# A change to a kernel

A Trainium2 kernel in raw Bass. Each change is traced through the code before it is run; then its result is given, and at the end why.

## The inputs

From the reference program:

~~~python
D_MODEL = 1024
BATCH = 1
SEQ = 128
DEPTH = 2
DEC_BATCH = 1
DEC_SEQ = 512
PAST_LEN = 128
GRID_W = 64
N_BRANCH = 3
BRANCH_W = D_MODEL // 2
HY_ORDER = 2
HY_WIDTH = BRANCH_W
HY_POS_BANDS = 16
HY_POS_DIM = 1 + 2 * HY_POS_BANDS
HY_FILT_HIDDEN = 64
HY_DECAY_TARGET = 1e-2
HY_FAST_DECAY = 0.3
HY_SLOW_DECAY = 1.5
NA_HEADS = 8
NA_HEAD_DIM = BRANCH_W // NA_HEADS
NA_WIN_ROWS = 8
NA_WIN_COLS = 16
DA_HEADS = 8
DA_HEAD_DIM = BRANCH_W // (2 * DA_HEADS)
DA_V_DIM = 2 * DA_HEAD_DIM
D_FF = -(-(8 * D_MODEL) // (3 * 256)) * 256
IN_W = 3 * HY_WIDTH + 3 * BRANCH_W + 3 * BRANCH_W + N_BRANCH * D_MODEL
ROPE_BASE = 10000.0
EPS = 1e-6
Q_BLOCK = 128
NEG_INF = -1e30
kernel_name = 'hybrid_diffusion_trunk_step'
~~~

The reference program's inputs, by name, type and shape:

~~~text
x_prompt: float32 [1, 128, 1024]
x_sample: float32 [1, 512, 1024]
cache_na_k: float32 [1, 2, 128, 8, 64]
cache_na_v: float32 [1, 2, 128, 8, 64]
cache_da_k: float32 [1, 2, 128, 8, 64]
cache_da_v: float32 [1, 2, 128, 8, 64]
c: float32 [1, 1024]
c_ctx: float32 [1024]
w_ada: float32 [2, 1024, 6144]
b_ada: float32 [2, 6144]
norm_mix: float32 [2, 1024]
norm_ffn: float32 [2, 1024]
w_in: float32 [2, 1024, 7680]
hy_conv_w: float32 [2, 3, 1536]
hy_conv_b: float32 [2, 1536]
hy_filt_w1: float32 [2, 33, 64]
hy_filt_b1: float32 [2, 64]
hy_filt_w2: float32 [2, 64, 64]
hy_filt_b2: float32 [2, 64]
hy_filt_w3: float32 [2, 64, 2048]
hy_filt_freq: float32 [2, 64]
hy_bias: float32 [2, 2, 512]
na_rpb: float32 [2, 8, 15, 31]
da_lambda: float32 [2, 4, 32]
da_subln: float32 [2, 64]
w_lift: float32 [2, 3, 512, 1024]
w_out: float32 [2, 1024, 1024]
w_ffn_in: float32 [2, 1024, 5632]
w_ffn_out: float32 [2, 2816, 1024]
norm_final: float32 [1024]
~~~

## The kernel

This version passes the check below. Parts that the changes do not touch are left out, as marked.

~~~python
import math
from contextlib import ExitStack
import numpy as np
import concourse.bass as bass
from concourse import mybir
F32 = mybir.dt.float32
F32R = mybir.dt.float32r
BF16 = mybir.dt.bfloat16
ALU = mybir.AluOpType
ACT = mybir.ActivationFunctionType
AX = mybir.AxisListType.X
DEPTH = 2
D = 1024
KD = D // 128
C = 128
L = 512
T = C + L
HALF = T // 2
NT = T // 128
BW = 512
KB = BW // 128
HEADS = 8
GW = 64
ROWS = L // GW
BLK = 16
DFF = 2816
KF = DFF // 128
KFH = KF // 2
FEAT = 33
HID = 64
EPS = 1e-6
NEG = -1e30
DA_SCALE = 32 ** -0.5
TW = T + 2
LAT0 = C + 1
N_UHY, N_NA, N_DA, N_MERGE, N_OUT = 12, 12, 12, 36, 8
N_FIN, N_FOUT = 2 * KFH, KFH
S_UHY = 0
S_NA = S_UHY + N_UHY
S_DA = S_NA + N_NA
S_MERGE = S_DA + N_DA
S_OUT = S_MERGE + N_MERGE
S_FFN = S_OUT + N_OUT
STRIPS = S_FFN + 2 * (N_FIN + N_FOUT)
N_ADA = 6 * KD
N_ADA1 = 2 * KD
ADA_SLOTS = 3
NA_BLOCKS = [[0, 1], [0, 1, 2], [1, 2, 3], [2, 3]]
NA_BIAS0 = [2, 1, 1, 0]
DA_SPANS = [((512, 640), (896, 1024)), ((0, 640), (896, 1536))]
MASK0 = [0, 2, 5, 8]
P_BADA, P_NMIX, P_NFFN, P_CW, P_CB, P_HB, P_END = 0, 48, 56, 64, 100, 112, 120
R_SUB, R_LAM, R_LI, R_END = 0, 64, 192, 194
W_LA, W_LB, W_CA, W_CB, W_EPS, W_M0, W_H0, W_END = 0, 1, 2, 3, 4, 5, 9, 11
def build(nc, a):
    ctx = ExitStack()
    with ctx:
        def sem(name):
            return ctx.enter_context(nc.semaphore(name))
        top = [-(-nc.sbuf_base // 32) * 32]
        def keep(name, shape, dt):
            size = int(np.prod(shape[1:])) * (2 if dt == BF16 else 4)
            t = nc.alloc_sbuf_tensor_at(name, list(shape), dt, offset=top[0])
            top[0] += -(-size // 32) * 32
            return t
        x = keep("x", [128, KD, T], F32)
        wraw = [keep(f"wraw{i}", [128, KD, 128], F32) for i in range(2)]
# ... lines 68 to 84 left out
        linv = keep("linv", [128, 16], F32)
        mods = keep("mods", [128, DEPTH, 2 * N_ADA1], F32)
        linvs = keep("linvs", [128, DEPTH, 16], F32)
        mx = keep("mx", [128, 4], F32)
# ... lines 89 to 96 left out
        def at(name, kib, shape, dt=F32):
            size = int(np.prod(shape[1:])) * (2 if dt == BF16 else 4)
            off = base + int(round(kib * 1024))
            assert off % 4 == 0 and off + size <= nc.sbuf_usable_end, (name, off + size)
            return nc.alloc_sbuf_tensor_at(name, list(shape), dt, offset=off)
        hhi = at("hhi", 0, [128, KD, T], F32R)
        hlo = at("hlo", 20, [128, KD, T], F32R)
        xin = at("xin", 0, [128, NT, D])
        hfull = at("hfull", 0, [128, NT, 4, BW])
        habs = at("habs", 40, [128, 2, 4, BW])
        heo = at("heo", 56, [128, NT, 2, BW])
        ctab = at("ctab", 76, [128, 4, L])
        stab = at("stab", 84, [128, 4, L])
# ... lines 110 to 112 left out
        csinv = at("csinv", 101, [128, C])
        decay = at("decay", 101.5, [128, NT, BW])
        hst = [at(f"hst{i}", 111.5 + 6 * i, [128, 3, BW]) for i in range(2)]
        feats = at("feats", 123.5, [FEAT, T])
        farg = at("farg", 126, [128, T])
        fk = at("fk", 128.5, [HID, T])
        habst = at("habst", 128.5, [128, BW])
        fw3 = at("fw3", 131, [128, 4, BW])
        fw1 = at("fw1", 139, [FEAT, HID])
        fw2 = at("fw2", 139.25, [HID, HID])
# ... lines 123 to 129 left out
        yhy_lo = at("yhy_lo", 40, [128, KB, T], F32R)
        zt = at("zt", 101.5, [128, NT, BW])
        yhy_hi = at("yhy_hi", 101.5, [128, KB, T], F32R)
        rawu = [at(f"rawu{i}", 111.5 + 2.625 * i, [128, TW + 2]) for i in range(2)]
        yr = [at(f"yr{i}", 116.75 + 4 * i, [128, 2, BW]) for i in range(2)]
        yt = at("yt", 124.75, [128, 4, BW])
        hld = [at(f"hld{i}", 132.75 + 6 * i, [128, 3, BW]) for i in range(2)]
        ztmp = [at(f"ztmp{i}", 144.75 + 2.625 * i, [128, TW]) for i in range(2)]
        naq = at("naq", 50.5, [128, KB, T])
        nak = at("nak", 60.5, [128, KB, T])
        yna_hi = at("yna_hi", 50.5, [128, KB, T], F32R)
        yna_lo = at("yna_lo", 60.5, [128, KB, T], F32R)
        nav = at("nav", 71, [128, NT, BW])
        nao = at("nao", 81, [128, NT, BW])
        nckt = at("nckt", 91, [128, BW])
        ncv = at("ncv", 93, [128, BW])
        nckT = at("nckT", 95, [128, KB, 128])
        nqz = [at(f"nqz{i}", 97 + i, [128, 2, 128]) for i in range(2)]
        bexp = at("bexp", 111.5, [128, HEADS, 5, 128])
        NRPB = 7 * 31 + 48
        rpbr = at("rpbr", 131.5, [128, HEADS, NRPB])
        nap = [at(f"nap{i}", 140 + 2 * i, [128, 512]) for i in range(2)]
        napt = [at(f"napt{i}", 144 + 2 * i, [128, 4, 128]) for i in range(2)]
        nkout = at("nkout", 148, [128, BW])
        nada = [at(f"nada{i}", 131.5 + 4 * i, [128, KD, 128]) for i in range(2)]
        daq = at("daq", 71, [128, KB, T])
        dak = at("dak", 81, [128, KB, T])
        yda_hi = at("yda_hi", 71, [128, KB, T], F32R)
        yda_lo = at("yda_lo", 81, [128, KB, T], F32R)
        dav = at("dav", 91, [128, NT, BW])
        dao = at("dao", 111.5, [128, NT, BW])
        dckt = at("dckt", 121.5, [128, BW])
        dcv = at("dcv", 123.5, [128, BW])
        dckT = at("dckT", 125.5, [128, KB, 128])
        dqz = [at(f"dqz{i}", 127.5 + 2 * i, [128, 4, 128]) for i in range(2)]
        dp1 = [at(f"dp1{i}", 133.5 + 5 * i, [128, 640]) for i in range(2)]
        dp2 = [at(f"dp2{i}", 136 + 5 * i, [128, 640]) for i in range(2)]
        dpt = [at(f"dpt{i}", 143.5 + 2.5 * i, [128, 5, 128]) for i in range(2)]
        dsw = at("dsw", 143.5, [128, L])
        draw = [at(f"draw{i}", 133.5 + 2.5 * i, [128, T]) for i in range(2)]
        dkout = at("dkout", 148.5, [128, BW])
        dosq = at("dosq", 125.5, [128, NT, BW])
        mghi = at("mghi", 111.5, [128, KD, T], F32R)
        mglo = at("mglo", 131.5, [128, KD, T], F32R)
# ... lines 174 to 181 left out
        PS = ctx.enter_context(nc.psum_tensor("PS", [128, 8, 512], F32))
        PSF = PS[:, :, :].rearrange("p b n -> p (b n)")
        spectra = nc.dram_tensor("spectra", [DEPTH, 2, NT, 128, 3, BW], F32, kind="Internal").ap()
        def pair(p):
            return PS[:, 2 * p:2 * p + 2, 0:HALF]
        def halves(ap):
            return ap.rearrange("p (h n) -> p h n", h=2)
        s_const = sem("consts_in")
        w_in = [sem(f"strip_in{i}") for i in range(2)]
# ... lines 191 to 209 left out
        s_hmm = sem("filter_sum")
        s_hev = sem("filter_kept")
        s_l1in = sem("filter_abs")
        s_l1 = sem("filter_l1")
        s_heo = sem("filter_even_odd")
        s_sp = sem("spectrum_sum")
        s_spev = sem("spectrum_kept")
        s_spout = [sem(f"spectrum_out{i}") for i in range(2)]
        s_mods = sem("mods_kept")
        s_layer_end = sem("layer_end")
        s_par = sem("params_in")
        s_tab = sem("tables_in")
        nada_in = [sem(f"late_ada_in{i}") for i in range(2)]
        nada_used = sem("late_ada_used")
        s_modr = sem("mod_ready")
        s_sq = sem("squares")
        s_ss = sem("square_sums")
        s_rt = sem("root")
        s_rs = sem("rstd_ready")
        s_t = sem("normed")
        s_hi = sem("h_hi")
        s_h = sem("h_ready")
        s_u = sem("uhy_sum")
        s_uraw = sem("uhy_raw")
        s_uconv = sem("uhy_conv")
# ... lines 235 to 270 left out
        s_dce = sem("da_turn_kept")
        s_dqz = sem("da_queries")
        s_lamv = sem("lambda_dots")
        s_lame = sem("lambda_exp")
        s_ds = sem("da_scores")
        s_dm = sem("da_max")
        s_dp = sem("da_probs")
        s_da = sem("da_diff")
        s_dt = sem("da_diff_turned")
        s_dpt = sem("da_pt_ready")
        s_dpv = sem("da_pv")
        s_do = sem("da_out_kept")
        s_dss = sem("da_square_sums")
# ... lines 284 to 309 left out
        layer_sems = range(s_layer_end.num, s_last.num + 1)
        def end_filters(eng, lay, clears=False):
            eng.drain().then_inc(s_filter_end, 1)
            if clears:
                eng.wait_ge(s_filter_end, 3)
                eng.sem_clear(filter_sems)
                eng.sem_inc(s_fcleared, 1)
            eng.wait_ge(s_fcleared, lay + 1)
        def end_layer(eng, lay, clears=False):
            eng.drain().then_inc(s_layer_end, 1)
            if clears:
                eng.wait_ge(s_layer_end, 3)
                eng.sem_clear(layer_sems)
                eng.sem_inc(s_cleared, 1)
            eng.wait_ge(s_cleared, lay + 1)
        block = ctx.enter_context(nc.Block())
        def grid(ap):
            return ap.rearrange("p (r b c) -> p b r c", r=ROWS, b=4)
        def rows_of(ap):
            return ap.rearrange("p (r c) -> p r c", c=BLK)
        def blocks_of(ap):
            return ap.rearrange("p (b r c) -> p b r c", b=4, c=BLK)
        @block.sync
        def _(sp):
# ... lines 334 to 342 left out
            with sp.Fori(0, DEPTH) as lay:
                for m in range(N_ADA1):
# ... lines 345 to 347 left out
                    sp.dma_start(ada[j][:, :, :].rearrange("p k n -> p (k n)"),
                                 a["w_ada"][lay, m]).then_inc(ada_in[j], 16)
                sp.wait_ge(s_fcleared, lay + 1)
                sp.sem_inc(s_sp_turn, 1)
# ... lines 352 to 359 left out
        def _(pool):
            pool.sem_inc(w_split, 2)
            with pool.Fori(0, DEPTH * STRIPS // 2) as i:
                for j in range(2):
                    pool.wait_ge(w_in[j], 16 * (i + 1))
                    pool.wait_ge(w_used, 2 * i + j + 2)
                    pool.sem_inc(s_turn, 1)
                    raw, hi, lo = (w[j][:, :, :].rearrange("p k n -> p (k n)") for w in (wraw, whi, wlo))
                    nc.gpsimd.tensor_scalar(hi, raw, 1.0, None, ALU.mult)
                    pool.drain()
                    nc.gpsimd.tensor_tensor(lo, raw, hi, ALU.subtract).then_inc(w_split, 1)
        @block.tensor
        def _(pe):
            pe.sem_inc(w_used, 2)
            def tiles_of(lay, idx, slot, work):
                pe.wait_ge(w_split, lay * STRIPS + idx + 3)
                for t, (kt, hi, lo, p, start, stop, done) in enumerate(work):
                    out = pair(p)
                    for m, (w, mv) in enumerate(((whi, hi), (whi, lo), (wlo, hi))):
                        for h in range(2):
                            ins = pe.matmul(out[:, h, :], w[slot][:, kt, :], mv[:, h * HALF:(h + 1) * HALF],
                                            start=start and m == 0, stop=stop and m == 2)
                            if t == m == h == 0:
                                ins.then_inc(w_used, 1)
                    if done is not None:
                        ins.then_inc(done, 1)
            def h_work(p, done):
                return [(k, hhi[:, k, :], hlo[:, k, :], p, k == 0, k == KD - 1,
                         done if k == KD - 1 else None) for k in range(KD)]
# ... lines 389 to 403 left out
            def norm_sums(waits):
                for k in range(KD):
                    pe.wait_ge(s_sq, waits + k + 1)
                    for h in range(2):
                        ins = pe.matmul(PS[:, h, 0:HALF], ones[:, :], sq[k % 2][:, h * HALF:(h + 1) * HALF],
                                        start=(k == 0), stop=(k == KD - 1))
                    ins.then_inc(s_ss, 1)
# ... lines 411 to 421 left out
            pe.wait_ge(s_table, 16 * 6)
            def ada_strip(lhs, ready, m, used):
                pe.wait_ge(*ready)
                for k in range(KD):
                    ins = pe.matmul(PS[:, 7, 2 * m:2 * m + 2], lhs[:, k, :], cs[:, k, :],
                                    start=(k == 0), stop=(k == KD - 1))
                ins.then_inc(used, 1)
            with pe.Fori(0, DEPTH) as lay:
                ada_n = [0]
                def ada_strips(n):
                    for _ in range(n):
                        m = ada_n[0]
                        if m == N_ADA1:
                            return
                        ada_n[0] += 1
                        j = m % ADA_SLOTS
                        ada_strip(ada[j], (ada_in[j], 16 * (m // ADA_SLOTS + 1)), m, ada_used)
# ... lines 439 to 451 left out
                for n in range(4 * NT):
# ... lines 453 to 455 left out
                    pe.matmul(PS[:, n % 4, :], farg[:, i * 128:(i + 1) * 128], fw3[:, q, :],
                              start=True, stop=True).then_inc(s_hmm, 1)
                    if n % 4 == 3:
                        ada_strips(1)
# ... lines 460 to 488 left out
            with pe.Fori(0, DEPTH) as lay:
# ... lines 490 to 501 left out
                for o in range(2):
# ... lines 503 to 517 left out
                    def forward(s, fc):
                        if s >= 2:
                            pe.wait_ge(s_y, 5 * o + s - 1)
                        for part, (lt, ct) in enumerate(((ctab, cctab), (stab, cstab))):
                            out = PS[:, 2 * (s % 2) + part, :]
                            if fc == 0:
                                ins = pe.matmul(out, ct[:, :], zt[:, 0, :], start=True, stop=True)
                            else:
                                for r in range(4):
                                    ins = pe.matmul(out, lt[:, r, (fc - 1) * 128:fc * 128], zt[:, 1 + r, :],
                                                    start=(r == 0), stop=(r == 3))
                        ins.then_inc(s_z, 1)
                    def inverse(s, fc):
                        pe.wait_ge(s_y, 5 * o + s + 1)
                        for c in range(KB):
                            for part, (lt, ct) in enumerate(((ctab, cctab), (sinv, csinv))):
# ... lines 534 to 537 left out
                                else:
                                    ins = pe.matmul(PS[:, 4 + c, :], w, lt[:, fc - 1, :],
                                                    start=(fc == 1 and part == 0), stop=(fc == 4 and part == 1))
                            if fc == 4:
                                ins.then_inc(s_inv, 1)
                        if fc == 0:
                            ins.then_inc(s_inv, 1)
                    for s, fc in enumerate(FC_ORDER):
                        forward(s, fc)
                        if s >= 1:
# ... lines 548 to 564 left out
                def na_scores(n):
                    qb, h = n // HEADS, n % HEADS
                    if n >= 2:
                        pe.wait_ge(s_np, n - 1)
                    pe.wait_ge(s_nqz, n // 2 + 1)
                    ch = h // 2
                    out = PS[:, n % 2, :]
                    q = nqz[n // 2 % 2][:, h % 2, :]
                    if qb == 0:
                        pe.matmul(out[:, 0:128], q, nak[:, ch, 0:C], start=True, stop=True).then_inc(s_ns, 1)
                        return
                    j = qb - 1
                    b0, nb = NA_BLOCKS[j][0], len(NA_BLOCKS[j])
                    lat0, cache0 = (128, 0) if j == 3 else (0, nb * 128)
                    lat = out[:, lat0:lat0 + nb * 128]
                    pe.matmul(lat, q, nak[:, ch, C + b0 * 128:C + (b0 + nb) * 128],
                              start=True, stop=False)
                    pe.matmul(lat, identb[:, :], maskb[:, MASK0[j]:MASK0[j] + nb, :], start=False, stop=True)
                    pe.matmul(out[:, cache0:cache0 + 128], q, nckT[:, ch, :],
                              start=True, stop=True).then_inc(s_ns, 1)
                def na_turn(n):
                    qb = n // HEADS
                    nk = 1 if qb == 0 else len(NA_BLOCKS[qb - 1]) + 1
                    pe.wait_ge(s_np, n + 1)
                    if n >= 2:
                        pe.wait_ge(s_npt, n - 1)
                    for i in range(nk):
                        ins = pe.transpose(PS[:, 2 + n % 2, i * 128:(i + 1) * 128],
                                           nap[n % 2][:, i * 128:(i + 1) * 128], ident[:, :])
                    ins.then_inc(s_nt, 1)
                def na_pv(n):
                    qb, h = n // HEADS, n % HEADS
                    pe.wait_ge(s_npt, n + 1)
                    if h == 0 and qb >= 2:
                        pe.wait_ge(s_no, qb - 1)
                    hc = slice(h * 64, (h + 1) * 64)
                    if qb == 0:
                        vs = [nav[:, 0, hc]]
                    else:
                        vs = [nav[:, 1 + b, hc] for b in NA_BLOCKS[qb - 1]]
                        vs = [ncv[:, hc]] + vs if qb == 4 else vs + [ncv[:, hc]]
                    for i, v in enumerate(vs):
                        ins = pe.matmul(PS[:, 4 + qb % 2, hc], napt[n % 2][:, i, :], v,
                                        start=(i == 0), stop=(i == len(vs) - 1))
                    ins.then_inc(s_npv, 1)
                na_scores(0)
                for n in range(40):
                    if n + 1 < 40:
                        na_scores(n + 1)
                    m = n - 2
                    if 0 <= m < N_ADA - N_ADA1:
                        ada_strip(nada[m % 2], (nada_in[m % 2], 16 * (m // 2 + 1)), m, nada_used)
                    na_turn(n)
                    if n >= 1:
                        na_pv(n - 1)
                na_pv(39)
                pe.wait_ge(s_modr, 2)
                for qb in range(NT):
                    pe.wait_ge(s_no, qb + 1)
                    if qb >= 2:
                        pe.wait_ge(s_yna, qb - 1)
                    for c in range(KB):
                        ins = pe.transpose(PS[:, 6 + qb % 2, c * 128:(c + 1) * 128],
                                           nao[:, qb, c * 128:(c + 1) * 128], ident[:, :])
# ... lines 629 to 633 left out
                        tiles_of(lay, S_DA + i * 4 + j, j % 2, h_work(j, s_dq))
                v_strips(lay, S_DA + 8, s_dv, (s_dqe, 12))
                pe.wait_ge(s_dcache, 32)
                for c in range(KB):
                    ins = pe.transpose(PS[:, 6, c * 128:(c + 1) * 128], dckt[:, c * 128:(c + 1) * 128], ident[:, :])
                ins.then_inc(s_dct, 1)
                pe.wait_ge(s_drope, 8)
                for c in range(KB):
                    ins = pe.transpose(PS[:, 7, c * 128:(c + 1) * 128], dak[:, c, 0:C], ident[:, :])
                ins.then_inc(s_dct, 1)
                pe.wait_ge(s_dve, 5)
                pe.wait_ge(s_dce, 2)
                def da_scores(n):
                    qb, ch = n // HEADS, n % HEADS // 2
                    pe.wait_ge(s_dqz, n // 2 + 1)
                    if n >= 2:
                        pe.wait_ge(s_dp, n - 1)
                    b = 3 * (n % 2)
                    q = [dqz[n // 2 % 2][:, 2 * (n % 2) + m, :] for m in range(2)]
                    for m in range(2):
                        ins = pe.matmul(PS[:, b + 1, 384 * m:384 * m + 128], q[m],
                                        dckT[:, ch, :] if qb else dak[:, ch, 0:C], start=True, stop=True)
                    if qb == 0:
                        ins.then_inc(s_ds, 2)
                        return
                    for m in range(2):
                        pe.matmul(PS[:, b + 2 * m, :], q[m], dak[:, ch, C:T], start=True, stop=True).then_inc(s_ds, 1)
                def da_turn(n):
                    pe.wait_ge(s_da, n + 1)
                    if n >= 1:
                        pe.wait_ge(s_dpt, n)
                    if n // HEADS:
                        for i in range(4):
                            pe.transpose(PS[:, 6, i * 128:(i + 1) * 128], dp1[n % 2][:, i * 128:(i + 1) * 128],
                                         ident[:, :])
                    if n >= 1:
                        pe.wait_ge(s_do, n)
                    pe.transpose(PS[:, 7, 0:128], dp1[n % 2][:, 512:640], ident[:, :]).then_inc(s_dt, 1)
                def da_pv(n):
                    qb, h = n // HEADS, n % HEADS
                    pe.wait_ge(s_dpt, n + 1)
                    hc = slice(h * 64, (h + 1) * 64)
                    vs = [(4, dav[:, 0, hc])] if qb == 0 else \
                        [(i, dav[:, 1 + i, hc]) for i in range(4)] + [(4, dcv[:, hc])]
                    for r, (i, v) in enumerate(vs):
                        ins = pe.matmul(PS[:, 7, 128:192], dpt[n % 2][:, i, :], v,
                                        start=(r == 0), stop=(r == len(vs) - 1))
                    ins.then_inc(s_dpv, 1)
                da_scores(0)
                for n in range(40):
                    if n + 1 < 40:
                        da_scores(n + 1)
                    if n >= 1:
                        da_pv(n - 1)
                    da_turn(n)
                da_pv(39)
                pe.wait_ge(s_don, 1)
                for qb in range(NT):
                    if qb >= 2:
                        pe.wait_ge(s_yda, qb - 1)
                    for c in range(KB):
                        ins = pe.transpose(PS[:, qb % 2, c * 128:(c + 1) * 128],
                                           dao[:, qb, c * 128:(c + 1) * 128], ident[:, :])
                    ins.then_inc(s_doT, 1)
                pe.wait_ge(s_yda, 5)
                ys = ((yhy_hi, yhy_lo), (yna_hi, yna_lo), (yda_hi, yda_lo))
                with pe.Fori(0, 2) as i:
                    for mp in range(2):
# ... lines 702 to 728 left out
                    def ffn_in(i, j, slot):
                        pe.wait_ge(s_gact, f * KFH + i * 2 + j + 1)
                        for u in range(2):
                            tiles_of(lay, s0 + (i * 2 + j) * 2 + u, (slot + u) % 2,
                                     h_work(2 * j + u, s_fi if u else None))
# ... lines 734 to 761 left out
        def _(act):
            A = nc.scalar.activation
            def norm_squares(waits, xwait):
                for k in range(KD):
                    if xwait is not None:
                        act.wait_ge(xwait[0], xwait[1] + k + 1)
                    if k >= 2:
                        act.wait_ge(s_ss, waits + k - 1)
                    A(sq[k % 2][:, :], x[:, k, :], ACT.Square).then_inc(s_sq, 1)
            def norm_root(waits):
                act.wait_ge(s_ss, waits + KD)
                A(halves(rstd[:, :]), PS[:, 0:2, 0:HALF], ACT.Sqrt, bias=wcol[:, W_EPS:W_EPS + 1],
                  scale=1.0 / D).then_inc(s_rt, 1)
            def norm_apply(waits, which):
                shift = 24 * which
                for k in range(KD):
                    act.wait_ge(s_t, waits + k + 1)
                    if k >= 2:
                        act.wait_ge(s_h, waits + k - 1)
                    for sgm, cols in enumerate((slice(0, C), slice(C, T))):
                        A(hf[k % 2][:, cols], tn[k % 2][:, cols], ACT.Identity,
                          bias=mod[:, shift + k, sgm:sgm + 1], scale=amod[:, which, k, sgm:sgm + 1])
                    act.drain()
                    A(hhi[:, k, :], hf[k % 2][:, :], ACT.Copy).then_inc(s_hi, 1)
# ... lines 786 to 825 left out
            with act.Fori(0, DEPTH) as lay:
# ... lines 827 to 853 left out
                for o in range(2):
                    def load_spectrum(s):
                        fc = FC_ORDER[s]
                        parts = 3 if fc < 2 else 2
                        u = 5 * o + s
                        if u >= 2:
                            act.wait_ge(s_y, u - 1)
                        act.dma_start(hld[u % 2][:, 0:parts, :], spectra[lay, o, fc, :, 0:parts, :]).then_inc(
                            s_hld[u % 2], 16)
# ... lines 863 to 869 left out
                    for c in range(KB):
                        if c >= 2:
                            act.wait_ge(s_zn, 4 * o + c - 1)
                        if o == 0 and c == 0:
                            act.wait_ge(s_uconv, 12)
                        A(ztmp[c % 2][:, 0:T + 1], uhy[:, c, 0:T + 1], ACT.Copy,
# ... lines 876 to 897 left out
                act.wait_ge(s_nct, 2)
                A(nkout[:, :], PS[:, 7, :], ACT.Copy).then_inc(s_nce, 1)
                act.wait_ge(s_nce, 2)
                act.dma_start(a["new_na_k"][lay], nkout[:, :]).then_inc(s_ko, 16)
                for n in range(40):
                    qb = n // HEADS
                    nk = 128 * (1 if qb == 0 else len(NA_BLOCKS[qb - 1]) + 1)
                    act.wait_ge(s_nm, n + 1)
                    if qb == 0 and n >= 2:
                        act.wait_ge(s_nt, n - 1)
                    src = PS[:, n % 2, 0:nk] if qb == 0 else nap[n % 2][:, 0:nk]
                    A(nap[n % 2][:, 0:nk], src, ACT.Exp, bias=nmx[:, n % 2:n % 2 + 1], scale=1.0,
                      accum_out=sums[:, 0, n:n + 1]).then_inc(s_np, 1)
                    if n < N_ADA - N_ADA1:
                        if n >= 2:
                            act.wait_ge(nada_used, n - 1)
                        act.dma_start(nada[n % 2][:, :, :].rearrange("p k n -> p (k n)"),
                                      a["w_ada"][lay, N_ADA1 + n]).then_inc(nada_in[n % 2], 16)
                for qb in range(NT):
                    act.wait_ge(s_noT, qb + 1)
                    src = PS[:, 6 + qb % 2, :]
                    A(yna_hi[:, :, qb * 128:(qb + 1) * 128], src.rearrange("p (c n) -> p c n", c=KB),
                      ACT.Copy).then_inc(s_nyhi, 1)
                act.wait_ge(s_yna, 5)
                act.wait_ge(s_ko, 16 * 2)
                act.dma_start(dckt[:, :], a["cache_da_k"][lay]).then_inc(s_dcache, 16)
                act.dma_start(dcv[:, :], a["cache_da_v"][lay]).then_inc(s_dcache, 16)
                act.wait_ge(s_lamv, 1)
                A(lamt[:, 66:68], lamt[:, 64:66], ACT.Exp).then_inc(s_lame, 1)
                for n in range(8):
# ... lines 928 to 936 left out
                act.wait_ge(s_dct, 1)
                A(dckT[:, :, :].rearrange("p c n -> p (c n)"), PS[:, 6, :], ACT.Copy).then_inc(s_dce, 1)
                act.wait_ge(s_dct, 2)
                A(dkout[:, :], PS[:, 7, :], ACT.Copy).then_inc(s_dce, 1)
                act.wait_ge(s_dce, 2)
                act.dma_start(a["new_da_k"][lay], dkout[:, :]).then_inc(s_ko, 16)
                def da_exp(n):
                    qb, b, q = n // HEADS, 3 * (n % 2), 2 * (n % 2)
                    act.wait_ge(s_dm, n + 1)
                    if n >= 2:
                        act.wait_ge(s_dt, n - 1)
                    (lo1, hi1), (lo2, hi2) = DA_SPANS[qb > 0]
                    A(dp1[n % 2][:, lo1:hi1], PSF[:, 512 * b + lo1:512 * b + hi1], ACT.Exp,
                      bias=nmx[:, q:q + 1], scale=DA_SCALE, accum_out=sum2[:, 2 * n:2 * n + 1])
                    A(dp2[n % 2][:, lo2 - 896:hi2 - 896], PSF[:, 512 * b + lo2:512 * b + hi2], ACT.Exp,
                      bias=nmx[:, q + 1:q + 2], scale=DA_SCALE,
                      accum_out=sum2[:, 2 * n + 1:2 * n + 2]).then_inc(s_dp, 1)
                def da_keep(n):
                    qb = n // HEADS
                    act.wait_ge(s_dt, n + 1)
                    if n >= 2:
                        act.wait_ge(s_dpv, n - 1)
                    lo = 0 if qb else 512
                    A(dpt[n % 2][:, :, :].rearrange("p i n -> p (i n)")[:, lo:640], PSF[:, 3072 + lo:3072 + 640],
                      ACT.Copy).then_inc(s_dpt, 1)
                da_exp(0)
                for n in range(40):
                    if n + 1 < 40:
                        da_exp(n + 1)
                    da_keep(n)
                act.wait_ge(s_dss, 1)
                A(ssq[:, :], ssq[:, :], ACT.Sqrt, bias=wcol[:, W_EPS:W_EPS + 1],
                  scale=1.0 / 64).then_inc(s_dsr, 1)
                for qb in range(NT):
                    act.wait_ge(s_doT, qb + 1)
                    A(yda_hi[:, :, qb * 128:(qb + 1) * 128], PS[:, qb % 2, :].rearrange("p (c n) -> p c n", c=KB),
                      ACT.Copy).then_inc(s_dyhi, 1)
                act.wait_ge(s_ko, 16 * 4)
                with act.Fori(0, 4) as i:
                    for b in range(3):
                        for m in range(2):
                            g = i * 6 + b * 2 + m
                            act.wait_ge(s_gate, g + 1)
# ... lines 980 to 990 left out
                    def ffn_act(i, j):
                        c = f * KFH + i * 2 + j
                        act.wait_ge(s_fi, c + 1)
                        act.wait_ge(s_gact, c + 1)
                        A(halves(silu[j][:, :]), pair(2 * j), ACT.Silu).then_inc(s_silu, 1)
                        act.wait_ge(s_gact, c + 3)
                        A(ahi[:, i * 2 + j, :], gact[j][:, :], ACT.Copy).then_inc(s_ahi, 1)
# ... lines 998 to 1005 left out
        def _(dve):
            V = nc.vector
# ... lines 1008 to 1011 left out
                def low(k):
                    dve.wait_ge(s_hi, waits + k + 1)
                    V.tensor_tensor(hlo[:, k, :], hf[k % 2][:, :], hhi[:, k, :], ALU.subtract).then_inc(s_h, 1)
# ... lines 1015 to 1032 left out
            with dve.Fori(0, DEPTH) as lay:
# ... lines 1034 to 1056 left out
                def even_odd(o):
                    for i in range(NT):
                        V.tensor_tensor(heo[:, i, 0, :], hfull[:, i, 2 * o, :], hfull[:, i, 2 * o + 1, :], ALU.add)
                        ins = V.tensor_tensor(heo[:, i, 1, :], hfull[:, i, 2 * o, :], hfull[:, i, 2 * o + 1, :],
                                              ALU.subtract)
                    ins.then_inc(s_heo, 1)
# ... lines 1063 to 1075 left out
                V.reciprocal(linvs[:, lay], PS[:, 6, 0:16])
                dve.wait_ge(ada_used, N_ADA1)
                V.tensor_copy(mods[:, lay], PS[:, 7, 0:2 * N_ADA1]).then_inc(s_mods, 1)
                end_filters(dve, lay, clears=True)
            def modulation(m0, m1, src):
                V.tensor_tensor(mod[:, m0:m1, :], src,
                                par[:, P_BADA + m0:P_BADA + m1].unsqueeze(2).broadcast_to([128, m1 - m0, 2]), ALU.add)
                dve.drain()
                w = m0 // N_ADA1
                g = par[:, P_NMIX + 8 * w:P_NMIX + 8 * w + 8].unsqueeze(2).broadcast_to([128, KD, 2])
                V.scalar_tensor_tensor(amod[:, w], mod[:, 24 * w + 8:24 * w + 16, :], 1.0, g,
                                       ALU.add, ALU.mult).then_inc(s_modr, 1)
            with dve.Fori(0, DEPTH) as lay:
# ... lines 1089 to 1160 left out
                def na_keep(n):
                    qb = n // HEADS
                    nk = 1 if qb == 0 else len(NA_BLOCKS[qb - 1]) + 1
                    dve.wait_ge(s_nt, n + 1)
                    if n >= 2:
                        dve.wait_ge(s_npv, n - 1)
                    V.tensor_copy(napt[n % 2][:, 0:nk, :].rearrange("p b n -> p (b n)"),
                                  PS[:, 2 + n % 2, 0:nk * 128]).then_inc(s_npt, 1)
                def na_out(qb):
                    dve.wait_ge(s_npv, 8 * qb + 8)
                    V.reciprocal(rsum[:, 0, 8 * qb:8 * qb + 8], sums[:, 0, 8 * qb:8 * qb + 8])
                    dve.drain()
                    V.tensor_tensor(nao[:, qb, :].rearrange("p (h d) -> p h d", h=HEADS),
                                    PS[:, 4 + qb % 2, :].rearrange("p (h d) -> p h d", h=HEADS),
                                    rsum[:, 0, 8 * qb:8 * qb + 8].unsqueeze(2).broadcast_to([128, HEADS, 64]),
                                    ALU.mult).then_inc(s_no, 1)
                def na_queries(u):
                    V.tensor_tensor(nqz[u % 2][:, :, :],
                                    naq[:, u % 4, u // 4 * 128:u // 4 * 128 + 128].unsqueeze(1).broadcast_to([128, 2, 128]),
                                    wcol[:, W_H0:W_H0 + 2].unsqueeze(2).broadcast_to([128, 2, 128]),
                                    ALU.mult).then_inc(s_nqz, 1)
# ... lines 1182 to 1184 left out
                for n in range(40):
                    na_max(n)
                    if n % 2 == 1 and n // 2 + 2 < 20:
                        na_queries(n // 2 + 2)
                    if n >= 1:
                        na_keep(n - 1)
                    if n >= 8 and n % 8 == 2:
                        na_out(n // 8 - 1)
                na_keep(39)
                na_out(4)
                dve.wait_ge(nada_used, N_ADA - N_ADA1)
                modulation(N_ADA1, N_ADA, PS[:, 7, 0:2 * (N_ADA - N_ADA1)].rearrange("p (m s) -> p m s", s=2))
                for qb in range(NT):
                    dve.wait_ge(s_nyhi, qb + 1)
# ... lines 1199 to 1210 left out
                for n in range(8):
                    dst, r = (daq, daq, daq, daq, dak, dak, dak, dak)[n], draw[n % 2]
                    dve.wait_ge(s_dqe, n + 1 + 4)
                    dve.drain()
# ... lines 1215 to 1220 left out
                    V.tensor_tensor(dst[:, n % 4, C:T], dst[:, n % 4, C:T], dsw[:, :], ALU.add).then_inc(s_drope, 1)
                def da_queries(u):
                    V.tensor_tensor(dqz[u % 2][:, :, :],
                                    daq[:, u % 4, u // 4 * 128:u // 4 * 128 + 128].unsqueeze(1).broadcast_to([128, 4, 128]),
                                    wcol[:, W_M0:W_M0 + 4].unsqueeze(2).broadcast_to([128, 4, 128]),
                                    ALU.mult).then_inc(s_dqz, 1)
                def da_max(n):
                    b, q = 3 * (n % 2), 2 * (n % 2)
                    for m, (lo, hi) in enumerate(DA_SPANS[n >= HEADS]):
                        dve.wait_ge(s_ds, 2 * n + m + 1)
                        V.tensor_reduce(mx[:, q + m:q + m + 1], PSF[:, 512 * b + lo:512 * b + hi], AX, ALU.max)
                    dve.drain()
                    V.tensor_scalar(nmx[:, q:q + 2], mx[:, q:q + 2], -DA_SCALE, None, ALU.mult).then_inc(s_dm, 1)
                def da_diff(n):
                    qb, c = n // HEADS, coef[:, n % 2:n % 2 + 1]
                    dve.wait_ge(s_dp, n + 1)
                    V.reciprocal(rsum2[:, 2 * n:2 * n + 2], sum2[:, 2 * n:2 * n + 2])
                    dve.drain()
                    V.scalar_tensor_tensor(c, sum2[:, 2 * n:2 * n + 1], rsum2[:, 2 * n + 1:2 * n + 2],
                                           lamt[:, 68:69], ALU.mult, ALU.mult)
                    dve.drain()
                    p1, p2 = dp1[n % 2], dp2[n % 2]
                    if qb:
                        V.scalar_tensor_tensor(p1[:, 0:512], p2[:, 128:640], c, p1[:, 0:512], ALU.mult, ALU.add)
                    V.scalar_tensor_tensor(p1[:, 512:640], p2[:, 0:128], c, p1[:, 512:640],
                                           ALU.mult, ALU.add).then_inc(s_da, 1)
                def da_out(n):
                    qb, h = n // HEADS, n % HEADS
                    dve.wait_ge(s_dpv, n + 1)
                    V.tensor_scalar(dao[:, qb, 64 * h:64 * h + 64], PS[:, 7, 128:192],
                                    rsum2[:, 2 * n:2 * n + 1], None, ALU.mult).then_inc(s_do, 1)
                dve.drain()
                da_queries(0)
                da_max(0)
                da_queries(1)
                for n in range(40):
                    da_diff(n)
                    if n + 1 < 40:
                        da_max(n + 1)
                    if n % 2 == 1 and n // 2 + 2 < 20:
                        da_queries(n // 2 + 2)
                    if n >= 1:
                        da_out(n - 1)
                da_out(39)
                dve.drain()
                V.tensor_tensor(dosq[:, :, :], dao[:, :, :], dao[:, :, :], ALU.mult)
                dve.drain()
                V.tensor_reduce(ssq[:, :], dosq[:, :, :].rearrange("p t (h d) -> p (t h) d", h=HEADS), AX,
                                ALU.add).then_inc(s_dss, 1)
                dve.wait_ge(s_dsr, 1)
                V.reciprocal(ssq[:, :], ssq[:, :])
                V.tensor_scalar(lamt[:, 0:64], rep[:, R_SUB:R_SUB + 64], rep[:, R_LI + 1:R_LI + 2], None, ALU.mult)
                dve.drain()
                o3 = dao[:, :, :].rearrange("p t (h d) -> p (t h) d", h=HEADS)
                V.tensor_tensor(o3, o3, ssq[:, :].unsqueeze(2).broadcast_to([128, 40, 64]), ALU.mult)
                dve.drain()
# ... lines 1277 to 1304 left out
                def add_to_x(m, p, gate, done):
                    p0, p1 = PS[:, 2 * p, :], PS[:, 2 * p + 1, :]
                    for src, cols, sgm in ((p0[:, 0:C], slice(0, C), 0), (p0[:, C:HALF], slice(C, HALF), 1),
                                           (p1[:, 0:HALF], slice(HALF, T), 1)):
                        ins = V.scalar_tensor_tensor(x[:, m, cols], src, mod[:, gate + m, sgm:sgm + 1],
                                                     x[:, m, cols], ALU.mult, ALU.add)
                    ins.then_inc(done, 1)
# ... lines 1312 to 1316 left out
                for f in range(2):
                    def ffn_mul(i, j):
                        c = f * KFH + i * 2 + j
                        dve.drain()
                        dve.wait_ge(s_silu, c + 1)
                        V.tensor_tensor(halves(gact[j][:, :]), halves(silu[j][:, :]), pair(2 * j + 1),
                                        ALU.mult).then_inc(s_gact, 1)
                        dve.wait_ge(s_ahi, c + 1)
                        V.tensor_tensor(alo[:, i * 2 + j, :], gact[j][:, :], ahi[:, i * 2 + j, :],
                                        ALU.subtract).then_inc(s_act, 1)
# ... lines 1327 to 1330 left out
                    for m in range(KD):
                        dve.wait_ge(s_f, f * 8 + m + 1)
                        add_to_x(m, m % 4, 40, s_xf)
                end_layer(dve, lay, clears=True)
            dve.wait_ge(s_rt, 1)
            V.reciprocal(rstd[:, :], rstd[:, :])
# ... lines 1337 to 1345 left out
        def _(sp):
            for n in range(2 * NT):
                i, g = n // 2, n % 2
                sp.wait_ge(s_yo, n + 1)
                sp.dma_start(a["y"][:, i, g * 512:(g + 1) * 512], yo[:, i, g * 512:(g + 1) * 512]).then_inc(s_out, 16)
            sp.wait_ge(s_out, 16 * 10)
SPECTRA = [("A", 0), ("B", 0), ("alt", 0), ("A", 1), ("B", 1), ("alt", 1),
           ("A", 2), ("B", 2), ("A", 3), ("B", 3), ("A", 4), ("B", 4)]
FC_ORDER = [1, 2, 3, 4, 0]
MAGIC = 1.5 * 2.0 ** 23
def _two_pi_parts():
    rest, parts = 2 * math.pi, []
    for bits in (10, 10):
        scale = 2.0 ** (bits - math.ceil(math.log2(rest)))
        part = math.floor(rest * scale) / scale
        parts.append(part)
        rest -= part
    return parts + [float(np.float32(rest))]
TWO_PI = _two_pi_parts()
PI_BELOW = float(np.nextafter(np.float32(math.pi), np.float32(0)))
def grid_rows(src):
    return bass.AP(src.tensor, src.offset, [list(src.ap[0]), [31, ROWS], [1, BLK]])
TOKENS = np.arange(L).reshape(ROWS, 4, BLK).transpose(1, 0, 2).reshape(-1)
# ... lines 1369 to 1373 left out
    def tables(size):
        k = np.arange(size)
        ang = np.pi * ((k[:, None] * k[None, :]) % (2 * size)) / size
        cos, sin = np.cos(ang).astype(f), np.sin(ang).astype(f)
        fwd, inv = sin.copy(), sin.copy()
        fwd[:, 0] = inv[0, :] = 1 - 2 * (k % 2)
        return cos, fwd, inv
# ... lines 1381 to 1424 left out
def kernel(**inputs):
# ... lines 1426 to 1434 left out
    def chunks(v):
        v = v.reshape(v.shape[:-1] + (-1, 128))
        return np.moveaxis(v, -1, 0).reshape(128, -1)
    def cols(w, c0, k=KD):
        return w[:, c0:c0 + 128].reshape(k, 128, 128).transpose(1, 0, 2).reshape(128, -1)
# ... lines 1440 to 1488 left out
    for k, v in n.items():
        v = np.ascontiguousarray(v)
        arrays[f"in_{k}"] = v
        aps[k] = nc.dram_tensor(f"in_{k}", v.shape, mb.dt.from_np(v.dtype), kind="ExternalInput").ap()
    for k, s in outs.items():
        aps[k] = nc.dram_tensor(f"out_{k}", s, mb.dt.float32, kind="ExternalOutput").ap()
# ... lines 1495 to 1498 left out
    nak, nav, dak, dav = (np.asarray(r[f"out_{k}"]) for k in ("new_na_k", "new_na_v", "new_da_k", "new_da_v"))
# ... lines 1500 to 1503 left out
~~~

## The check

Each version is built for the chip and then run in the instruction-level simulator with its race detector on. The run must end, and the outputs must be finite and agree with the reference within bounds. A version can fail by a data race, a semaphore race, a deadlock, NaN or inf, wrong values, a read of memory that it has not written, or a refusal by the build. The simulator fills memory that was never written with NaN and refuses most reads of bytes that still belong to an earlier tile. The race detector takes semaphore waits and drains, with what follows from them, as order. Queue order serves between TensorE's matmuls and transposes, except in the row-tile case below; on another engine it does not order a compute instruction's write after an earlier compute instruction's read, whatever the distance. It also counts as data races, when nothing orders them, two engines on one PSUM bank and 32-partition quadrant, reads included; two matmuls from different row tiles of one tiling mode into one bank and quadrant; and two Pool instructions in which different Q7 cores both read or both write the same 16 partitions, the cores being counted from each operand's start partition. A wait on an engine's compute instruction covers its earlier compute instructions. Most reads of SBUF or PSUM bytes last written under another tensor's name are refused, padding included.

## Change 1, to the kernel above

~~~diff
--- before.py
+++ after.py
@@ -45,6 +45,7 @@
 N_ADA = 6 * KD
 N_ADA1 = 2 * KD
 ADA_SLOTS = 3
+NADA_SLOTS = 3
 NA_BLOCKS = [[0, 1], [0, 1, 2], [1, 2, 3], [2, 3]]
 NA_BIAS0 = [2, 1, 1, 0]
 DA_SPANS = [((512, 640), (896, 1024)), ((0, 640), (896, 1536))]
@@ -150,8 +151,8 @@
         rpbr = at("rpbr", 131.5, [128, HEADS, NRPB])
         nap = [at(f"nap{i}", 140 + 2 * i, [128, 512]) for i in range(2)]
         napt = [at(f"napt{i}", 144 + 2 * i, [128, 4, 128]) for i in range(2)]
-        nkout = at("nkout", 148, [128, BW])
-        nada = [at(f"nada{i}", 131.5 + 4 * i, [128, KD, 128]) for i in range(2)]
+        nkout = at("nkout", 99, [128, BW])
+        nada = [at(f"nada{i}", k, [128, KD, 128]) for i, k in enumerate((131.5, 135.5, 148))]
         daq = at("daq", 71, [128, KB, T])
         dak = at("dak", 81, [128, KB, T])
         yda_hi = at("yda_hi", 71, [128, KB, T], F32R)
@@ -219,7 +220,7 @@
         s_layer_end = sem("layer_end")
         s_par = sem("params_in")
         s_tab = sem("tables_in")
-        nada_in = [sem(f"late_ada_in{i}") for i in range(2)]
+        nada_in = [sem(f"late_ada_in{i}") for i in range(NADA_SLOTS)]
         nada_used = sem("late_ada_used")
         s_modr = sem("mod_ready")
         s_sq = sem("squares")
@@ -613,7 +614,8 @@
                         na_scores(n + 1)
                     m = n - 2
                     if 0 <= m < N_ADA - N_ADA1:
-                        ada_strip(nada[m % 2], (nada_in[m % 2], 16 * (m // 2 + 1)), m, nada_used)
+                        ada_strip(nada[m % NADA_SLOTS], (nada_in[m % NADA_SLOTS], 16 * (m // NADA_SLOTS + 1)), m,
+                                  nada_used)
                     na_turn(n)
                     if n >= 1:
                         na_pv(n - 1)
@@ -643,20 +645,21 @@
                 ins.then_inc(s_dct, 1)
                 pe.wait_ge(s_dve, 5)
                 pe.wait_ge(s_dce, 2)
-                def da_scores(n):
+                def da_scores(n, first):
                     qb, ch = n // HEADS, n % HEADS // 2
-                    pe.wait_ge(s_dqz, n // 2 + 1)
-                    if n >= 2:
-                        pe.wait_ge(s_dp, n - 1)
                     b = 3 * (n % 2)
                     q = [dqz[n // 2 % 2][:, 2 * (n % 2) + m, :] for m in range(2)]
-                    for m in range(2):
-                        ins = pe.matmul(PS[:, b + 1, 384 * m:384 * m + 128], q[m],
-                                        dckT[:, ch, :] if qb else dak[:, ch, 0:C], start=True, stop=True)
-                    if qb == 0:
-                        ins.then_inc(s_ds, 2)
-                        return
-                    for m in range(2):
+                    if first:
+                        pe.wait_ge(s_dqz, n // 2 + 1)
+                        if n >= 2:
+                            pe.wait_ge(s_dp, n - 1)
+                        for m in range(2):
+                            ins = pe.matmul(PS[:, b + 1, 384 * m:384 * m + 128], q[m],
+                                            dckT[:, ch, :] if qb else dak[:, ch, 0:C], start=True, stop=True)
+                        if qb == 0:
+                            ins.then_inc(s_ds, 2)
+                    if qb:
+                        m = 0 if first else 1
                         pe.matmul(PS[:, b + 2 * m, :], q[m], dak[:, ch, C:T], start=True, stop=True).then_inc(s_ds, 1)
                 def da_turn(n):
                     pe.wait_ge(s_da, n + 1)
@@ -679,14 +682,16 @@
                         ins = pe.matmul(PS[:, 7, 128:192], dpt[n % 2][:, i, :], v,
                                         start=(r == 0), stop=(r == len(vs) - 1))
                     ins.then_inc(s_dpv, 1)
-                da_scores(0)
+                for n in range(2):
+                    da_scores(n, True)
+                    da_scores(n, False)
                 for n in range(40):
-                    if n + 1 < 40:
-                        da_scores(n + 1)
-                    if n >= 1:
-                        da_pv(n - 1)
+                    if n + 2 < 40:
+                        da_scores(n + 2, True)
                     da_turn(n)
-                da_pv(39)
+                    if n + 2 < 40:
+                        da_scores(n + 2, False)
+                    da_pv(n)
                 pe.wait_ge(s_don, 1)
                 for qb in range(NT):
                     if qb >= 2:
@@ -909,10 +914,11 @@
                     A(nap[n % 2][:, 0:nk], src, ACT.Exp, bias=nmx[:, n % 2:n % 2 + 1], scale=1.0,
                       accum_out=sums[:, 0, n:n + 1]).then_inc(s_np, 1)
                     if n < N_ADA - N_ADA1:
-                        if n >= 2:
-                            act.wait_ge(nada_used, n - 1)
-                        act.dma_start(nada[n % 2][:, :, :].rearrange("p k n -> p (k n)"),
-                                      a["w_ada"][lay, N_ADA1 + n]).then_inc(nada_in[n % 2], 16)
+                        j = n % NADA_SLOTS
+                        if n >= NADA_SLOTS:
+                            act.wait_ge(nada_used, n - NADA_SLOTS + 1)
+                        act.dma_start(nada[j][:, :, :].rearrange("p k n -> p (k n)"),
+                                      a["w_ada"][lay, N_ADA1 + n]).then_inc(nada_in[j], 16)
                 for qb in range(NT):
                     act.wait_ge(s_noT, qb + 1)
                     src = PS[:, 6 + qb % 2, :]
@@ -960,10 +966,11 @@
                     A(dpt[n % 2][:, :, :].rearrange("p i n -> p (i n)")[:, lo:640], PSF[:, 3072 + lo:3072 + 640],
                       ACT.Copy).then_inc(s_dpt, 1)
                 da_exp(0)
+                da_exp(1)
                 for n in range(40):
-                    if n + 1 < 40:
-                        da_exp(n + 1)
                     da_keep(n)
+                    if n + 2 < 40:
+                        da_exp(n + 2)
                 act.wait_ge(s_dss, 1)
                 A(ssq[:, :], ssq[:, :], ACT.Sqrt, bias=wcol[:, W_EPS:W_EPS + 1],
                   scale=1.0 / 64).then_inc(s_dsr, 1)
@@ -1251,16 +1258,17 @@
                                     rsum2[:, 2 * n:2 * n + 1], None, ALU.mult).then_inc(s_do, 1)
                 dve.drain()
                 da_queries(0)
+                da_queries(1)
                 da_max(0)
-                da_queries(1)
+                da_max(1)
                 for n in range(40):
                     da_diff(n)
-                    if n + 1 < 40:
-                        da_max(n + 1)
-                    if n % 2 == 1 and n // 2 + 2 < 20:
-                        da_queries(n // 2 + 2)
                     if n >= 1:
                         da_out(n - 1)
+                    if n + 2 < 40:
+                        da_max(n + 2)
+                    if n % 2 == 1 and (n + 5) // 2 < 20:
+                        da_queries((n + 5) // 2)
                 da_out(39)
                 dve.drain()
                 V.tensor_tensor(dosq[:, :, :], dao[:, :, :], dao[:, :, :], ALU.mult)
~~~

### Trace

1. The diff in order.
 - `NADA_SLOTS = 3`: a new constant.
 - `nkout` moves from 148 to 99 KiB. `nada` gets a third slot at 148 (offsets 131.5, 135.5, 148; 4 KiB each).
 - `nada_in`: three semaphores instead of two.
 - PE late ada: slot `m % 3`, count `16 * (m // 3 + 1)`.
 - PE `da_scores(n, first)`: the second latent matmul is split off. Banks `b`, `b+1`, `b+2` with b = 0 or 3; semaphores `s_dqz`, `s_dp`, `s_ds`.
 - PE loop: scores run two ahead; order is first half, turn, second half, `da_pv(n)`. Banks 6 and 7.
 - ACT late ada loads: three slots, waiting `nada_used >= n - 2`.
 - ACT: `da_exp` runs two ahead, after `da_keep`.
 - DVE: `da_max` runs two ahead, `da_out` moves before it, and `da_queries` gets index `(n + 5) // 2`. Buffers `dqz`, `nmx`, `mx`.

2. `nkout` covers 99 to 101. `nqz` ends at 99, `nckT` at 97 and `csinv` starts at 101, so the printed NA tensors are clear. Lines 110 to 112 are left out; whatever lies there is in any case overwritten by `dav` (91 to 101) in each layer. Can an earlier PE read still be pending? ACT writes `nkout` after `s_nct` 2, from PE instructions issued after the forward and inverse sums, and a wait on an engine's compute instruction covers its earlier compute instructions. The write names all its bytes before the DMA reads them, after `s_nce` 2.

3. Can `dav` overwrite `nkout` while the store still reads it? ACT waits `s_ko` 32 before the DA part. The V strips carry `(s_dqe, 12)`, and DVE waits on the same semaphore up to 12, so it is fed by the evacuations. The feeding line is left out (928 to 936, after the `s_ko` wait); `v_strips` is also partly left out. The printed order points to safety.

4. Third `nada` slot, 148 to 152. `napt[1]` ends at 148. `ztmp[1]` (147.375 to about 149.9) was used in the hyena part; the load at n = 2 follows `s_nm` 3, behind DVE and PE work of the NA part. `dkout` at 148.5 is written after `s_dct` 2, which follows all strips on PE. The end grows at most from `mglo`'s 151.5 to 152; the total cannot be formed because the kept tensors are partly left out.

5. Late ada counts: 48 - 16 = 32 strips. Load 3 goes to slot 0 and waits `nada_used` 1, which strip 0 gives. Load 31 goes to slot 1 and waits 29, given by strip 28, also slot 1. Strip 31 waits `nada_in[1]` 16 * 11; slot 1 receives loads 1, 4, ..., 31, which is 11. Could ACT block PE? At n, ACT waits for strip n - 3, which PE issues in iteration n - 1 right after `na_scores(n)`; exp n already needed those scores. It closes.

6. `da_scores` counts. For qb = 0 the first half adds 2 to `s_ds` and the second half nothing; for qb > 0 each half adds 1. `da_max(n)` waits 2n + 1 and 2n + 2, matching. The second half issues without its own wait, but the first half waited `s_dp >= n - 1`, so exp n - 2 has left all three banks. DVE's m = 0 span reads bank b and columns 0:128 of b + 1, while the pending second half writes only bank b + 2. No bank conflict.

7. Banks 6 and 7. `da_turn(n)` waits `s_dpt` n before bank 6 and `s_do` n before bank 7. `da_pv(n)` waits `s_dpt` n + 1, so ACT's copy is over. `da_out(n)` reads after `s_dpv` n + 1, and the next bank 7 write waits for it. In DVE, `da_out(n-1)` now precedes `da_max(n+2)`; it needs only `da_pv(n-1)`, from PE's previous iteration. `turn(n)` needs `da_diff(n)` and `da_out(n-1)`, both before that `da_max`. No cycle here.

8. `nmx` and `dp1`. `da_max(n+2)` rewrites `nmx` after `da_diff(n)` waited `s_dp` n + 1, so exp n has read it. `da_exp(n+2)` waits `s_dt` n + 1, so turn n has read `dp1[n % 2]`; `dp2` was read before `s_da` n + 1. The reuse of `mx` has the drains of `da_diff` between. These close.

9. `da_queries` index. Which u are produced? Before the loop: 0 and 1. In the loop, odd n with `(n + 5) // 2`: n = 1 gives 3, n = 3 gives 4, n = 5 gives 5, n = 33 gives 19, and n = 35 gives 20, which fails `< 20`. The former index at n = 1 was `1 // 2 + 2` = 2. So u = 2 is never made. Increments of `s_dqz` per layer: 2 + 17 (u = 3 to 19) = 19.

10. First effect. PE at iteration 2 issues `da_scores(4, True)`, waiting `s_dqz >= 3`. DVE reaches 3 at n = 1 with u = 3, written to `dqz[1]` after `da_max(3)` saw `s_ds` 8, so no overlap with scores 2 and 3. Scores 4 and 5 then read `dqz[0]`, still holding u = 0: finite but wrong queries. u = 4 overwrites `dqz[0]` at n = 3, after `da_max(5)` saw `s_ds` 12; ordered. Scores 6 read `dqz[1]` with u = 3, the right data. No race, and those bytes were written under their own name.

11. Middle trip: scores 20 at PE n = 18 need `s_dqz >= 11`. After DVE n = 17 the count is 2 + 9 = 11, so it runs. In general scores k (even) need k / 2 + 1, reached at DVE n = k - 3.

12. Last trips: scores 36 need 19, reached at DVE n = 33. Scores 38, at PE n = 36, wait `s_dqz >= 38 // 2 + 1` = 20. DVE n = 35 skips its call, since 20 is not below 20, and n = 37 and 39 give 21 and 22. Nothing else printed increments `s_dqz`. PE stops before `da_turn(36)`. DVE at n = 36 passes `da_diff(36)` and `da_out(35)`, then waits in `da_max(38)` for `s_ds` 77, which needs scores 38. ACT waits in `da_keep(36)` for `s_dt` 37. All three stand still, in layer 0.

13. Weighing. The wrong queries for heads 4 and 5 of block 0 are certain, but no output is compared unless the run ends. The missing twentieth `s_dqz` increment stops PE on every schedule. The placement of `nkout` and the at most 512 extra bytes are only possible faults. The forecast is a hang in the first layer's DA loop.

Verdict before the run: it deadlocks (chance of passing: 2 in 100).

### Result

The version deadlocked.

~~~text
DeadlockException: Deadlock detected!
simulate(): machine quiescent with 7 timeline(s) still parked — deadlock:
  Core 0: PE waits for DVE, DVE waits for PE.
  The program has branches, so an instruction said to be still to come may never run.
  Core 0: PE is stuck at I-3533 (EventSemaphore, just before kernel.py:657): da_queries (Sem190) is 19 and must be >= 20. DVE I-9356 (TensorTensor, kernel.py:1230) adds 1 on each pass of its loop, and DVE is stuck in that loop at I-9927; 18 more instructions would add to it.
  Core 0: DVE is stuck at I-9927 (TensorReduce, kernel.py:1238): da_scores (Sem193) is 76 and must be >= 77. PE I-2886 (Matmult, kernel.py:657) adds 2 on each pass of its loop, and PE is stuck in that loop at I-3533; 71 more instructions would add to it.
  Core 0: PL is stuck at I-369 (EventSemaphore, just before kernel.py:369): strip_used (Sem104) is 38 and must be >= 39. PE I-809 (Matmult, kernel.py:381) adds 1 on each pass of its loop, and PE is stuck in that loop at I-3533; 79 more instructions would add to it.
  Core 0: SP is stuck at I-10386 (FusedRegOps, just before kernel.py:358): strip_split (Sem103) is 39 and must be >= 40. PL I-364 (TensorTensor, kernel.py:371) adds 1 on each pass of its loop, and PL is stuck in that loop at I-369; 1 more instruction would add to it.
  Core 0: ACT is stuck at I-8083 (EventSemaphore, just before kernel.py:966): da_diff_turned (Sem197) is 36 and must be >= 37. PE I-2895 (Matmult, kernel.py:674) adds 1 on each pass of its loop, and PE is stuck in that loop at I-3533; 39 more instructions would add to it.
~~~

## Trying a fix

Steps 9 and 12 found this fault. The message's `da_queries` at 19 against 20 is their missing twentieth `s_dqz` increment, and `da_scores` at 76 against 77 is `da_max(38)` waiting for those scores. The repair must supply u = 2, once and in order.

~~~diff
--- before.py
+++ after.py
@@ -1268,6 +1268,6 @@
                     if n + 2 < 40:
                         da_max(n + 2)
-                    if n % 2 == 1 and (n + 5) // 2 < 20:
-                        da_queries((n + 5) // 2)
+                    if n % 2 == 1 and (n + 3) // 2 < 20:
+                        da_queries((n + 3) // 2)
                 da_out(39)
                 dve.drain()
~~~

Odd n from 1 to 35 now gives u = 2 to 19, so `s_dqz` reaches 20 and each slot holds its own heads. `da_queries(u)` overwrites the queries of scores 2u - 4 and 2u - 3; `da_max(n + 2)` has just seen the latter end. Scores 38 find their count after n = 35. The remaining risk lies in what the hang hid: `nkout` under `dav`, whose writer is partly left out, and the third `nada` slot. Both look ordered, so passing is likely. Chance of passing: 91 in 100.

The patched version passed the check.

The run confirms that the loop now ends and that the outputs agree with the reference; the patched version was not run on a chip. It cures the fault: every u from 0 to 19 is made once, with no added wait. At odd n the new index gives the same values as the former `n // 2 + 2`, and the rest of the change stays. One sentence of the forecast was inexact: `da_max(n + 2)` waits for scores 2u - 1, not 2u - 3. Scores 2u - 4 and 2u - 3 come earlier on PE, so that wait covers them. The hang did not hide the moves of `nkout` and `nada` up to the DA loop of layer 0: the late ada strips and the writing of `dav` there were over before the DA loop began. The forecast guessed at left-out lines about `nkout` and `dav`; the pass bears out the order for the checker only.

## Why change 1 failed

A wait for at least a count, on a semaphore that is cleared after each layer, ends only if the increments of that layer reach it. The rule comes from the waits in `da_scores`, and the Trainium skill's page on debugging hangs names unsatisfiable semaphore waits as a cause, so on a chip the same wait could never be met (not run). Before the change `n // 2 + 2` gave 2 to 19 at odd n from 1 to 35, joining the two calls before the loop without a gap.

The trace in hindsight. Step 9 decided it, and step 12 carried it to the stop; both hold. The message's `strip_used` of 38 is 2 + 36 strips through the DA strips of layer 0, agreeing with step 12's placement.

Step 10's second fault, scores 4 and 5 reading u = 0 from `dqz[0]`, follows from the code, but the failing run stopped before any output was compared. The patched version makes u = 2 in its turn and lacks it.

Steps 2, 3 and 4 leaned on left-out lines (neighbours of `nkout`, the feed of `s_dqe`, the space total). The patched version keeps those moves and passes, which settles them for the checker only.

To carry over. When a loop is run further ahead and its producer's index is rewritten, list every index made by prologue and loop together, and compare the total with the consumer's last wait value.
